# A change to a kernel

A Trainium2 kernel in raw Bass for eight cores. Each change is traced through the code before it is run; then its result is given, and at the end why.

## The inputs

From the reference program:

~~~python
D_MODEL = 1024
BATCH = 1
SEQ = 512
DEPTH = 1
GDN_HEADS = 4
GDN_DK = 64
GDN_DV = 64
GDN_CONV = 4
GDN_CHUNK = 64
MOBA_HEADS = 4
MOBA_HD = 64
MOBA_BLOCK = 256
MOBA_TOPK = 3
MOBA_QCHUNK = 32
MLA_HEADS = 4
MLA_Q_LORA = 192
MLA_KV_LORA = 128
MLA_NOPE = 64
MLA_ROPE = 32
MLA_V = 64
MLA_QBLOCK = 128
ROPE_THETA = 10000.0
S5_GROUP = 16
S5_GROUPS = 16
S5_WIDTH = S5_GROUP * S5_GROUPS
S5_STATE = 64
D_FF = 2816
FFN_CONV = 3
EPS = 1e-6
GDN_W = GDN_HEADS * GDN_DV
MOBA_W = MOBA_HEADS * MOBA_HD
MLA_W = MLA_HEADS * MLA_V
D_MIX = GDN_W + MOBA_W + MLA_W + S5_WIDTH
SPLITS = (GDN_HEADS * GDN_DK, GDN_HEADS * GDN_DK, GDN_W, GDN_W, GDN_HEADS, GDN_HEADS,
          MOBA_W, MOBA_W, MOBA_W,
          MLA_Q_LORA, MLA_KV_LORA, MLA_ROPE,
          S5_WIDTH)
N_IN = sum(SPLITS)
kernel_name = 'hymba_style_hybrid_trunk'
~~~

The reference program's inputs, by name, type and shape, before any split over the cores:

~~~text
x: float32 [1, 512, 1024]
norm1_g: float32 [1, 1024]
w_in: float32 [1, 1024, 2408]
gdn_conv_w: float32 [1, 4, 768]
gdn_a_log: float32 [1, 4]
gdn_dt_bias: float32 [1, 4]
gdn_norm_g: float32 [1, 64]
mla_q_norm_g: float32 [1, 192]
mla_w_uq: float32 [1, 192, 384]
mla_kv_norm_g: float32 [1, 128]
mla_w_ukv: float32 [1, 128, 512]
s5_lam_re: float32 [1, 16, 64]
s5_lam_im: float32 [1, 16, 64]
s5_b_re: float32 [1, 16, 64, 16]
s5_b_im: float32 [1, 16, 64, 16]
s5_c_re: float32 [1, 16, 16, 64]
s5_c_im: float32 [1, 16, 16, 64]
s5_d: float32 [1, 16, 16]
s5_log_dt: float32 [1, 16]
s5_glu_w: float32 [1, 256, 256]
s5_glu_b: float32 [1, 256]
w_out: float32 [1, 1024, 1024]
norm2_g: float32 [1, 1024]
ffn_w_up: float32 [1, 1024, 5632]
ffn_conv_w: float32 [1, 3, 5632]
ffn_w_down: float32 [1, 2816, 1024]
final_norm_g: float32 [1024]
~~~

## The kernel

This version passes the check below. Parts that the changes do not touch are left out, as marked.

~~~python
import math
from contextlib import ExitStack
import numpy as np
import concourse.bass as bass
from concourse import mybir
F32 = mybir.dt.float32
BF16 = mybir.dt.bfloat16
ALU = mybir.AluOpType
ACT = mybir.ActivationFunctionType
AX = mybir.AxisListType
CORES = 8
RING = 3
STRIP = 64
P = 128
L = 512
OWN = L // CORES
HALO = 2
WIN = OWN + HALO
W0 = L - WIN
PAD = WIN
D = 1024
KD = D // P
H = 4
HD = 64
PAIRS = H // 2
CH = 64
NCH = L // CH
QC = 2
QT = QC * CH
CONV = 4
QW = QT + CONV
LEVELS = 6
QLORA, KVLORA, ROPE, MLA_QK = 192, 128, 32, 96
G, GW, NS = 16, 16, 64
ST = G * NS // P
PROBS = 3
BLK = 4
DFF = 2816
JF = DFF // P
UPG = JF // 2
EPS = 1e-6
BIG = 1e30
ROUND = 1.5 * 2.0 ** 23
TWO_PI = (6.28125, 1.9350051879882812e-3, 3.0199159819567529e-7)
A_Q, A_K, A_V, A_Z, A_A, A_B, M_Q, M_K, M_V, C_Q, C_KV, C_KR, S_U = (
    0, 256, 512, 768, 1024, 1028, 1032, 1288, 1544, 1800, 1992, 2120, 2152)
MIX_ORDER = [0, 1, 6, 7, 2, 3, 4, 5]
WEAVE = """
m1.0.1 bt gkk.1 lt0 m2.0.1 lt1 uA:4 gkq.1 uA m1.0.2 lt2 gv.1 lt3 krope.0 uB:2 m2.0.2 uB:2 m1.1.0 uB:2
m1.0.3 uB:2 m1.1.1 z.0 su m2.0.3 m2.1.1 z.1 mk0:2 m1.0.4 horner.0 m1.1.2 mk0:2 m2.0.4 mk0:1 m2.1.2 mk0:2
m1.0.5 mk0:1 m1.1.3 cq m2.0.5 css m2.1.3 bu.0 yt.0 kvss m1.1.4 bu.1 zm:1 guw.0 zm:1 m2.1.4 zm:1 gpt.0 zm m1.1.5 scan.0 rec.0.0 mk1:2
m2.1.5 scan.1 rec.0.1 mk1:1 yt.1 scan.2 mk1:1 rec.0.2 mk1:1 cqn.0 guw.1 rec.0.3 mk1:1 rec.0.4 mk1:2 rec.0.5 mlaq gpt.1 y.0 rec.0.6 gelu.0 mlak0 rec.1.0
mlak1 rec.1.1 kcopy.0 glu.0 glu.1 mlavA gws.0 rec.1.2 mlavB gfin.0 rec.1.3 gout.0 score.0 rec.1.4 gfac.0
score.1 rec.1.5 gouT.0 score.2 diag.0 rec.1.6 out.2 gws.1 out.3 gfin.1 gout.1 gfac.1
pt.0 diag.1 score.3 out.0 pt.1 pv.0 gouT.1 diag.2 score.4 out.1 pt.2 pv.1 diag.3 score.5
pt.3 pv.2 diag.4 score.6 out.4 pt.4 pv.3 diag.5 score.7 out.5
pt.5 pv.4 diag.6 pt.6 pv.5 diag.7 pt.7 pv.6 out.6 pv.7 out.7
"""
CONSTS = [("ident", P), ("zeros", HALO), ("istack", CH), ("blockones", P), ("dmask", CH), ("level", LEVELS * CH),
          ("selbc", 2 * P), ("seltok", 16), ("scanmask", L), ("steps", P), ("ropec", L), ("ropes", L), ("bmask", 2),
          ("mask", L)]
CO, _at = {}, 0
for _n, _w in CONSTS:
    CO[_n] = _at
    _at += _w
CONST_COLS = _at
VECS = [("n1", KD), ("n2", KD), ("conv", CONV * 6), ("qn", 2), ("kvn", 1), ("glub", 2), ("sd", 2), ("gn", 1), ("lre", ST),
        ("lim", ST), ("ldt", ST), ("dtb", 1), ("alog", 1), ("sign", 1), ("taps", 3 * 2 * JF), ("b", 2 * ST * GW), ("c", 2 * ST * GW)]
VO, _at = {}, 0
for _n, _w in VECS:
    VO[_n] = _at
    _at += _w
VEC_COLS = _at
UNIT = 4 * D
IN_UNITS = 6
U_TOK, U_LATE = 2, 5
U_OUT0 = IN_UNITS
U_FFN0 = U_OUT0 + 2
DPU = 4
DOWNS = -(-JF // DPU)
FFN_ORDER = [("up", 0), ("up", 1)]
for _n in range(DOWNS):
    FFN_ORDER += [("up", _g) for _g in (2 * _n + 2, 2 * _n + 3) if _g < UPG] + [("down", _n)]
UNITS = U_FFN0 + len(FFN_ORDER)
WARM = 3
WUQ, WUKV, WGLU = 2 * D, 3 * D, 3 * D + 512
def constants(core):
    c = np.zeros((P, CONST_COLS), np.float32)
    def put(name, a):
        c[:a.shape[0], CO[name]:CO[name] + a.shape[1]] = a
    r = np.arange(P)
    j, i = r[:, None] % CH, np.arange(CH)[None, :]
    put("ident", np.eye(P, dtype=np.float32))
    put("istack", (j == i).astype(np.float32))
    put("blockones", (r[:, None] // HD == r[None, :] // HD).astype(np.float32))
    put("dmask", np.where(i >= j, 0.0, -BIG).astype(np.float32))
    for l in range(LEVELS):
        s = 1 << l
        m = (j > i) & (i // (2 * s) == j // (2 * s)) & (i // s != j // s)
        c[:, CO["level"] + CH * l:CO["level"] + CH * (l + 1)] = m
    for p in range(PAIRS):
        for a in range(2):
            h = 2 * p + a
            for base in (0, 32):
                c[base + h, CO["selbc"] + P * p + HD * a:CO["selbc"] + P * p + HD * (a + 1)] = 1.0
            for q in range(4):
                c[32 * q + h, CO["seltok"] + 8 * a + 2 * q + p] = 1.0
    put("scanmask", np.broadcast_to((np.arange(L) % CH != 0).astype(np.float32), (P, L)))
    put("steps", np.broadcast_to(np.arange(P, 0, -1).astype(np.float32), (P, P)))
    start = OWN * (core + 1) - L
    freq = np.float32(10000.0) ** (-np.arange(0, ROPE, 2, dtype=np.float32) / np.float32(ROPE))
    ang = np.maximum(np.arange(start, start + L), 0).astype(np.float32)[None, :] * freq.astype(np.float32)[:, None]
    cos, sin = np.cos(ang).astype(np.float32), np.sin(ang).astype(np.float32)
    put("ropec", np.tile(np.concatenate([cos, cos]), (4, 1)))
    put("ropes", np.tile(np.concatenate([-sin, sin]), (4, 1)))
    put("bmask", (r[:, None] // NS == np.arange(2)[None, :]).astype(np.float32))
    key, query = np.arange(L)[None, :], (W0 + np.arange(WIN))[:, None]
    real = (key + start >= 0) | (query + start < 0)
    put("mask", np.where((key <= query) & real, 0.0, -BIG).astype(np.float32))
    return c
def vectors(a):
    v = np.zeros((P, VEC_COLS), np.float32)
    def put(name, arr, row=0, col=0):
        v[row:row + arr.shape[0], VO[name] + col:VO[name] + col + arr.shape[1]] = arr
# ... lines 125 to 132 left out
    put("gn", np.tile(a["gdn_norm_g"][0][:, None], (2, 1)))
# ... lines 134 to 139 left out
    put("sign", -np.ones((H, 1), np.float32), row=96)
    put("taps", a["ffn_conv_w"][0].reshape(3 * 2 * JF, P).T)
    for r, name in enumerate(("s5_b_re", "s5_b_im")):
        b = a[name][0].reshape(ST, 2, NS, GW).transpose(1, 2, 0, 3).reshape(P, ST * GW)
        put("b", b, col=ST * GW * r)
    for r, name in enumerate(("s5_c_re", "s5_c_im")):
        b = a[name][0].reshape(ST, 2, GW, NS).transpose(1, 3, 0, 2).reshape(P, ST * GW)
        put("c", b, col=ST * GW * r)
    return v
def weight_units(a):
    w_in, u = a["w_in"][0], np.zeros((UNITS, P, UNIT), np.float32)
    def cols(at, n, width=P):
        t = np.zeros((KD, P, width), np.float32)
        t[:, :, :n] = w_in[:, at:at + n].reshape(KD, P, n)
        return t.transpose(1, 0, 2).reshape(P, KD * width)
# ... lines 155 to 161 left out
    both = np.concatenate([w_in[:, M_V:M_V + 256], w_in[:, S_U:S_U + 256]], 1)
    u[U_TOK] = both.reshape(KD, P, 512).transpose(1, 0, 2).reshape(P, UNIT)
    u[3] = np.concatenate(half(M_K) + half(S_U), 1)
    u[4] = np.concatenate(half(A_Z) + half(M_Q), 1)
# ... lines 166 to 175 left out
    for n in range(2):
        u[U_OUT0 + n] = out[4 * n:4 * n + 4].transpose(1, 0, 2).reshape(P, UNIT)
    up = a["ffn_w_up"][0].reshape(KD, P, 2, UPG, 256)
    up = up.transpose(3, 1, 0, 2, 4).reshape(UPG, P, UNIT)
    down = np.zeros((DPU * DOWNS, P, D), np.float32)
    down[:JF] = a["ffn_w_down"][0].reshape(JF, P, D)
    down = down.reshape(-1, DPU, P, D).transpose(0, 2, 1, 3).reshape(-1, P, UNIT)
    for i, (part, n) in enumerate(FFN_ORDER):
        u[U_FFN0 + i] = (up if part == "up" else down)[n]
    return u
_INS = ["x", "norm1_g", "w_in", "gdn_conv_w", "gdn_a_log", "gdn_dt_bias", "gdn_norm_g", "mla_q_norm_g",
# ... lines 187 to 189 left out
def hybrid_core(nc, a):
    ctx = ExitStack()
    with ctx:
        def sb(name, shape, dt=F32):
            return ctx.enter_context(nc.sbuf_tensor(name, shape, dt))
        def sem(name):
            return ctx.enter_context(nc.semaphore(name))
        def sems(name):
            return [sem(f"{name}{p}") for p in range(PAIRS)]
        const = sb("const", [P, CONST_COLS])
        vec = sb("vec", [P, VEC_COLS])
        ring = sb("ring", [P, RING, UNIT])
        hT = sb("hT", [P, KD, PAD + L])
        rstd = sb("rstd", [P, L])
# ... lines 204 to 217 left out
        GDN = 4 * 2 * L + 3 * L + 2 * 2 * QT
# ... lines 219 to 234 left out
        BC = 2 * ST * 2 * GW
# ... lines 236 to 256 left out
        conv = [magz[:].rearrange("p s t -> p (s t)")[:, 4 * OWN * b:4 * OWN * b + 4 * OWN].rearrange("p (m t) -> p m t", m=4)
                for b in range(2)]
        g_all = gkv[:].rearrange("p j t -> p (j t)")[:, 0:JF * OWN].rearrange("p (j t) -> p j t", j=JF)
        rstd_row = gate[:, 0, :]
        def frame(k, first=0, n=L):
            return hT[:, k, PAD + first:PAD + first + n]
        blocks_of, stack_of = [], []
        for p in range(PAIRS):
# ... lines 265 to 271 left out
            BLOCKED = at
# ... lines 273 to 280 left out
            s["vnew"] = gk[p][:, 2 * QT:3 * QT].rearrange("p (c v) -> p c v", c=QC)
            blocks_of.append(b)
            stack_of.append(s)
        k0_raw = stack_of[0]["U"].rearrange("p c i -> p (c i)")
        rA, rB = (mov[0:4].rearrange("p b n -> p (b n)")[:, L * n:L * n + L] for n in range(2))
        gate_arg, gate_log = (mov[0:100].rearrange("p b n -> p (b n)")[64:100, L * n:L * n + L] for n in range(2))
        rC, rD = (utok[0:4].rearrange("p b n -> p (b n)")[:, L * n:L * n + L] for n in range(2))
        squares = s5buf[:, 0:KD * L].rearrange("p (k t) -> p k t", k=KD)
        power = s5buf[:, 0:S5T].rearrange("p (r s t) -> p r s t", r=2, s=ST)
        tmp = s5buf[:, S5T:S5T + 4 * ST * WIN]
        prod = tmp.rearrange("p (m s t) -> p m s t", m=4, s=ST)
        zprod = tmp[:, 0:4 * L].rearrange("p (m s b c) -> p m s b c", m=4, s=ST // 2, b=BLK)
        rotated = s5buf[:, 0:2 * ST * WIN].rearrange("p (r n) -> p r n", r=2)
        apart = s5buf[:, 2 * ST * WIN:3 * ST * WIN].rearrange("p (f m t) -> p f m t", f=2, m=4)
        rot4 = rotated.rearrange("p r (s t) -> p r s t", s=ST)
        late = hT[:].rearrange("p k t -> p (k t)")
        k96 = late[0:MLA_QK, 0:H * L].rearrange("p (h t) -> p h t", h=H)
        mlav = late[:, H * L:H * L + D].rearrange("p (b n) -> p b n", b=BLK)
        prob = [late[0:WIN, H * L + D + L * b:H * L + D + L * b + L] for b in range(PROBS)]
        ropet = utok[:].rearrange("p b n -> p (b n)").rearrange("p (m t) -> p m t", m=2)
        x2T = utok[:].rearrange("p b n -> p (b n)")[:, 0:KD * WIN].rearrange("p (k t) -> p k t", k=KD)
        junk = mov[:].rearrange("p b n -> p (b n)")
        x2_squares = junk[:, 0:KD * WIN].rearrange("p (k t) -> p k t", k=KD)
        gain = rstd
        swapped = mix[0:32].rearrange("p k t -> p (k t)")[:, 0:L]
        y_sb = gkv[:].rearrange("p j t -> p (j t)")[:, JF * OWN:JF * OWN + L]
        slots = [[ring[:, r, :]] for r in range(RING)] + [[late[:, 0:UNIT]], [rot[:], s5w[:, 0:2 * D]]]
        slots += [[arena[:, UNIT * n:UNIT * n + UNIT]] for n in range(4)]
        S_FRAME, S_S5, S_GDN, S_S5BUF = RING, RING + 1, RING + 2, RING + 5
        FFN_SLOTS = [S_S5, S_S5BUF, U_LATE % RING, S_GDN, S_GDN + 1, S_GDN + 2, U_OUT0 % RING, S_FRAME,
                     (U_OUT0 + 1) % RING]
        ps = ctx.enter_context(nc.psum_tensor("ps", [P, 8 * L], F32))
        def bank(b, n=L, at=0):
            return ps[:, b * L + at:b * L + at + n]
        both_parts = ps[:, 4 * L:8 * L].rearrange("p (h q c a i) -> p h q c a i", h=2, q=PAIRS, c=NCH // 2, a=2)
        beta_k = utok[:].rearrange("p b n -> p (b n)").rearrange("p (c a i) -> p c a i", c=NCH, a=2)
        YT = ps[0:CH, 2 * L:4 * L].rearrange("p (c n) -> p c n", c=NCH)
        WB = ps[:, 2 * L:4 * L]
        s_x = [sem(f"frame_loaded{k}") for k in range(KD)]
        s_const, s_vec, s_win, s_gain, s_store = (sem(n) for n in (
            "constants_loaded", "vectors_loaded", "window_loaded", "gain_loaded", "stored"))
        slot_loaded = [sem(f"weights_loaded{s}") for s in range(RING + 6)]
        first_loaded = [sem(f"first_tile_loaded{m}") for m in range(3)]
        tile_done = sem("tile_in_psum")
        side_done, side_used = ({n: sem(f"{n}_{what}") for n in ("qss", "tok")} for what in ("in_psum", "used"))
        tile_used = [sem(f"tile_used{b}") for b in range(2)]
        act_step, dve_step, pool_step = sem("scalar_step"), sem("vector_step"), sem("pool_step")
        cleared, identity_set, blocks_clear, pad_clear, masks16 = (sem(n) for n in (
            "constants_set", "identity_set", "blocks_cleared", "pad_cleared", "bf16_masks_ready"))
        s_n1, sq_ready, sq_added, gained, raw_used, rms_ps, rstd_ready, h_ready, k0_conv = (sem(n) for n in (
            "gain1_loaded", "squares", "squares_added", "frame_times_gain", "unnormed_used", "square_sums", "rstd_ready",
            "h_ready", "k0_convolved"))
        conv0, silu_done, row_act, row_dve = (sem(n) for n in (
            "conv_first_tap", "silu_done", "rows_by_scalar", "rows_by_vector"))
        qsq, q_ready = sem("q_squares"), sem("q_normed")
        pre_ps, pre_act, pre_dve, late_ps, late_act, late_dve = (sems(n) for n in (
            "operands_in_psum", "operands_by_scalar", "operands_by_vector", "outputs_in_psum", "outputs_by_scalar",
            "outputs_by_vector"))
        K_NORMED, DECAY_ARG, BETA_K, LT_DONE, KW_KD_DONE, ATT_DONE, BETA_V = range(1, 8)
        K_SUMS, GAMMA, BETA, KK, KQ, V_TOKENS = range(1, 7)
        K_SQUARES, K_FACTOR, G_LAST, G_EXP, K_HALF, K_BLOCKS, DECAY = range(1, 8)
        U_W, W_T, TRANSITIONS, W_STATE, O_PS, O_T = range(1, 7)
        U_DONE, W_DONE, WT_DONE, PT_DONE, O_SQUARES, O_FACTOR = range(1, 7)
        V_NEW, O_SUMS, O_HALF, O_NORMED, MIXED = range(1, 6)
        GATE_LOGS, GAMMAS, LAST_LESS_GAMMA, BETA_DECAY = range(1, 5)
        qd_ready, vbd_ready, m1_ps, m1_ready, x_ready, yt_ps, invT_ready, m2_ps, kv_ps, state_ready = (sems(n) for n in (
            "qd_blocks", "v_blocks", "m1_ps", "m1_ready", "inverse", "inverse_transposed", "inverse_blocks", "m2_ps",
            "state_ps", "state_ready"))
        z_ready = sem("z_silu_ready")
        (s5_act, s5_dve, mag_ready, rot_ready, power_ready, bbd_ready, ct_ready, z_ps, z_used, zred_ready,
         bu_ps, rot_prod, rot_sum, apart_ready, unrot, xs_ready, y_ps, yd_ready, gelu_ready, glu_ps, glu_sig, s5mix,
         magz_ready, scanned) = (sem(n) for n in (
            "s5_by_scalar", "s5_by_vector", "decay_powers", "rotations", "powers", "b_blocks", "c_blocks",
            "block_states_ps", "block_states_used", "block_states", "bu_ps", "rotated_products",
            "rotated_sums", "inputs_apart", "unrotated_products", "states_ready", "y_ps", "y_plus_d", "gelu", "glu_ps",
            "glu_gate", "s5_mixed", "scan_decay", "states_scanned"))
        (cq_fac, kv_fac, cq_ready, kv_ready, q_copied, krot, kcopy) = (
            sem(n) for n in ("cq_factor", "ckv_factor", "cq_normed", "ckv_normed", "mla_q_copied", "rope_key",
                             "rope_key_copied"))
        sc_ps, sc_max, p_exp, diag_ready, pT_ps, pT_ready, pv_done, attmix = (sem(n) for n in (
            "scores", "scores_max", "prob_exp", "norm_diagonal", "prob_transposed", "probT_ready", "pv_done",
            "attention_mixed"))
        out_done, x2_ready, x2_sq, h2_ready = (sem(n) for n in ("out_product", "x2_ready", "x2_squares", "h2_ready"))
        up_done, up_scaled, up_tap, up_mid, up_conv, up_silu, g_ready, row_ps, row_ready, down_done = (
            sem(n) for n in ("up_in_psum", "up_scaled", "up_first_tap", "up_second_tap", "up_conv_done", "up_silu", "g_ready",
                             "norm_row_ps", "norm_row_ready", "down_done"))
        x3_sq, x3_sum, x3_fac, y_ready = (sem(n) for n in ("x3_squares", "x3_sums", "x3_factor", "out_ready"))
        def C(name, w=None, lo=0, hi=P, off=0):
            return const[lo:hi, CO[name] + off:CO[name] + off + (w or dict(CONSTS)[name])]
        def V(name, col=0, n=1, lo=0, hi=P):
            return vec[lo:hi, VO[name] + col:VO[name] + col + n]
        ident, istack = C("ident"), C("istack")
        S = lambda k: s5p[:, k, :]
        def blocks(t, c):
            return t[:, c].rearrange("p a i -> p (a i)")
        def flat(t):
            return t.rearrange("p c i -> p (c i)")
        def half(t, e):
            return t[HD * e:HD * e + HD]
        def ps3(b, n=NCH, at=0):
            return bank(b, n * CH, at).rearrange("p (c i) -> p c i", c=n)
        PARTS = {n: 8 for n in ("misc", "k0", "v0", "k1", "v1", "ckv", "mk0", "mk1", "mvA", "mvB", "uA", "uB")}
        PARTS.update(q=2, su=2, zm=4, cq=2)
        SUB = {"misc": (0, 0), "k0": (0, 1), "v0": (0, 2), "k1": (0, 3), "v1": (1, 0), "q": (1, 1), "ckv": (1, 3),
               "mk0": (3, 0), "mk1": (3, 1), "su": (3, 2), "zm": (4, 0), "cq": (5, 0)}
        SILU = ["k0", "v0", "q", "k1", "v1"]
        SIDE = {"qss": 2, "tok": 3}
        def done(name):
            return (side_done[name], 1) if name in SIDE else (tile_done, TN[name] + 1)
        def used(name):
            return (side_used[name], 1) if name in SIDE else (tile_used[TN[name] % 2], TN[name] // 2 + 1)
        def tile_bank(name):
            return SIDE[name] if name in SIDE else TN[name] % 2
        slot_of = [u % RING if u < U_FFN0 else FFN_SLOTS[(u - U_FFN0) % len(FFN_SLOTS)] for u in range(UNITS)]
        turn = [slot_of[:u + 1].count(slot_of[u]) for u in range(UNITS)]
        def loaded(u):
            return slot_loaded[slot_of[u]], 16 * len(slots[slot_of[u]]) * turn[u]
        def slot(u):
            return slots[slot_of[u]][0]
        def weights_at(u, at, n):
            pieces = slots[slot_of[u]]
            piece, at = divmod(at, UNIT // len(pieces))
            return pieces[piece][:, at:at + n]
        def tile(name):
            return [("proj", (name, i)) for i in range(PARTS.get(name, 1))] + [("evac", name)]
        def planned(text):
            steps, parts = [], {}
            for word in text.split():
                name, _, n = word.partition(":")
                step, *args = name.split(".")
                if args:
                    args = tuple(int(x) for x in args)
                    steps.append((step, args[0] if len(args) == 1 else args))
                    continue
                first, whole = parts.get(name, 0), PARTS.get(name, 1)
                parts[name] = min(first + int(n or whole), whole)
                steps += [("proj", (name, i)) for i in range(first, parts[name])]
                if parts[name] == whole:
                    steps.append(("evac", name))
            return steps
        ORDER = [("rms", 0)] + tile("misc")[:8] + [("s5coef", 0), ("rmssum", 0), ("evac", "misc"), ("norm", 0), ("rows", 0)]
        ORDER += tile("k0") + [("rows", 1)] + tile("v0") + [("rows", 2), ("s5tab", 0)] + tile("q")
        ORDER += [("rows", 3), ("silu", "k0"), ("silu", "v0"), ("silu", "q"), ("identity", 0)] + tile("k1") + tile("tok")
        ORDER += [("s5bar", 0)] + tile("v1")[:4] + [("gnorm", 0)] + tile("v1")[4:6] + tile("qss")[:1] + tile("v1")[6:]
        ORDER += [("gates", 0), ("evac", "qss"), ("s5mag", 0)] + tile("ckv")[:5]
        ORDER += [("gkk", 0)] + tile("ckv")[5:] + [("silu", "k1"), ("silu", "v1")] + tile("mvA")[:3] + [("gkq", 0)]
        ORDER += tile("mvA")[3:] + [("gv", 0), ("s5pow", 0), ("gnorm", 1)] + tile("mvB")[:3] + [("m1", (0, 0))] + tile("mvB")[3:5]
        ORDER += [("gates", 1)] + tile("mvB")[5:]
        ORDER += planned(WEAVE)
        OUTS = [arg for step, arg in ORDER if step == "out"]
        TILES = [arg for step, arg in ORDER if step == "evac" and arg not in SIDE]
        TN = {n: i for i, n in enumerate(TILES)}
        UNIT_FREE = {0: [done("k1")], 1: [done("ckv")], 2: [done("uB")], 3: [done("mk1")], 4: [done("zm")],
                     5: [done("mlavB"), (glu_ps, 2)]}
        for n in range(2):
            UNIT_FREE[U_OUT0 + n] = [(out_done, max(i + 1 + (i == KD - 1) for i, k in enumerate(OUTS) if k // 4 == n))]
        for i, (part, n) in enumerate(FFN_ORDER):
            UNIT_FREE[U_FFN0 + i] = [(up_done if part == "up" else down_done, n + 1)]
        def slot_free(u):
            if turn[u] > 1:
                return UNIT_FREE[max(v for v in range(u) if slot_of[v] == slot_of[u])]
            first = {S_FRAME: [(pv_done, 2 * H)], S_S5: [(y_ps, 1)], S_S5BUF: [(y_ps, 1)]}
            first.update({S_GDN + n: [(late_dve[p], MIXED) for p in range(1 if n == 0 else PAIRS)] for n in range(3)})
            return first.get(slot_of[u], [])
        def head_of(u):
            return u // H, u % H
        SCALE = (HD ** -0.5, MLA_QK ** -0.5)
        wide_free = {}
        last = None
        count = [0, 0]
        for step, arg in ORDER:
            key = (step, arg)
            if step == "m1" and arg[1] or step == "yt":
                p = arg if step == "yt" else arg[0]
                wide_free[key] = last
                count[p] += 2
                last = (invT_ready[p], count[p])
            elif step == "guw":
                wide_free[key] = last
                last = (late_act[arg], W_DONE)
            elif step == "gpt":
                wide_free[key] = last
                last = (late_act[arg], PT_DONE)
        block = ctx.enter_context(nc.Block())
        @block.sync
        def _(sp):
            sp.dma_start(n1[:], a["vectors"][:, 0:KD]).then_inc(s_n1, 16)
            for k in range(KD):
                sp.dma_start(frame(k), a["frame"][k]).then_inc(s_x[k], 16)
                if k == 0:
                    sp.dma_start(slot(0)[:, 0:D], a["weights"][0][:, 0:D]).then_inc(first_loaded[0], 16)
            sp.dma_start(vec[:], a["vectors"]).then_inc(s_vec, 16)
            for m in range(1, 3):
                sp.dma_start(slot(0)[:, D * m:D * m + D], a["weights"][0][:, D * m:D * m + D]).then_inc(first_loaded[m], 16)
            sp.dma_start(const[:], a["constants"]).then_inc(s_const, 16)
            sp.dma_start(slot(0)[:, 3 * D:], a["weights"][0][:, 3 * D:]).then_inc(loaded(0)[0], 16)
            for u in range(1, UNITS):
                for s, n in slot_free(u):
                    sp.wait_ge(s, n)
                if u == U_FFN0:
                    sp.wait_ge(*used("mlaq"))
                    sp.dma_start(x2T.rearrange("p k t -> p (k t)"), a["window"]).then_inc(s_win, 16)
                pieces = slots[slot_of[u]]
                n = UNIT // len(pieces)
                for i, piece in enumerate(pieces):
                    m = n if u < UNITS - 1 else min(n, D * (JF - DPU * (DOWNS - 1)) - n * i)
                    if m > 0:
                        sp.dma_start(piece[:, 0:m], a["weights"][u][:, n * i:n * i + m]).then_inc(loaded(u)[0], 16)
                if u == U_FFN0 + len(FFN_SLOTS):
                    sp.wait_ge(kv_ready, 1)
                    for hf in range(2):
                        sp.dma_start(gain[OWN * hf:OWN * hf + OWN, :],
                                     a["gain"][:, L * hf:L * hf + L].broadcast_to([OWN, L])).then_inc(s_gain, 16)
            sp.wait_ge(y_ready, 1)
            for hf in range(2):
                sp.dma_start(a["out"][:, L * hf:L * hf + L], y_sb[OWN * hf:OWN * hf + OWN, :]).then_inc(s_store, 16)
            sp.wait_ge(s_store, 32)
        @block.tensor
        def _(pe):
            def mm(out, lhsT, rhs, start=True, stop=True):
                return pe.matmul(out, lhsT, rhs, start=start, stop=stop)
            def strips(out, lhsT, rhs, start=True, stop=True):
                for at in range(0, lhsT.shape[-1], STRIP):
                    ins = mm(out[at:at + STRIP], lhsT[:, at:at + STRIP], rhs, start, stop)
                return ins
            def weights_of(name):
                if name in ("misc", "k0", "v0"):
                    pe.wait_ge(first_loaded[SUB[name][1]], 16)
                elif name in SUB:
                    pe.wait_ge(*loaded(SUB[name][0]))
                elif name in ("mvA", "mvB", "uA", "uB"):
                    pe.wait_ge(*loaded(U_TOK))
            def project(name, i):
                b, ins = tile_bank(name), None
                if i == 0:
                    weights_of(name)
                    if name not in SIDE and TN[name] >= 2:
                        pe.wait_ge(*used(TILES[TN[name] - 2]))
                if name in ("misc", "k0", "v0", "k1", "v1", "ckv", "mk0", "mk1"):
                    u, sub = SUB[name]
                    if name == "misc":
                        pe.wait_ge(gained, i + 1)
                    if name == "v0":
                        pe.wait_ge(h_ready, i + 1)
                    ins = mm(bank(b), slot(u)[:, D * sub + P * i:D * sub + P * i + P], frame(i), i == 0, i == KD - 1)
                    if name == "k0" and i < KD - 1:
                        ins.then_inc(raw_used, 1)
                elif name in ("mvA", "mvB", "uA", "uB"):
# ... lines 529 to 532 left out
                    for k in (k0, k0 + 1):
                        ins = mm(bank(b, 256, 256 * (m % 2)), frame(k, first, P),
                                 slot(U_TOK)[:, 512 * k + col:512 * k + col + 256], k == 0, k == KD - 1)
                elif name in ("q", "su", "zm", "cq"):
                    u, sub = SUB[name]
                    n, m_rows = (QW, P) if name == "q" else (WIN, QLORA - P if name == "cq" and i else P)
                    for k in range(KD):
                        w = slot(u)[:, D * (sub + i) + P * k:D * (sub + i) + P * k + m_rows]
                        ins = strips(bank(b, n, n * i)[0:m_rows], w, frame(k, L - n, n), k == 0, k == KD - 1)
                elif name == "qss":
# ... lines 543 to 569 left out
                elif name == "mlaq":
                    pe.wait_ge(cq_ready, 2)
                    for m in range(4):
                        w = slot(U_LATE)[:, WUQ + P * m:WUQ + P * m + P]
                        w1 = slot(U_LATE)[0:64, WUQ + 512 + P * m:WUQ + 512 + P * m + P]
                        strips(bank(b, WIN, WIN * m), w, cq[:, 0], True, False)
                        ins = strips(bank(b, WIN, WIN * m), w1, cq[0:64, 1], False, True)
                elif name in ("mlak0", "mlak1"):
                    pe.wait_ge(kv_ready, 1)
                    m = WUKV + P * int(name[-1])
                    ins = mm(bank(b), slot(U_LATE)[:, m:m + P], ckv[:])
                else:
                    for m in range(2):
                        t = 2 * (name == "mlavB") + m
                        ins = mm(bank(b, 256, 256 * m), ckv[:, P * t:P * t + P],
                                 slot(U_LATE)[:, WUKV + 256:WUKV + 512])
                if i == PARTS.get(name, 1) - 1:
                    ins.then_inc(done(name)[0], 1)
            def inverse_transposed(p, l, key):
                s = stack_of[p]
                pe.wait_ge(x_ready[p], l + 1)
                if wide_free[key]:
                    pe.wait_ge(*wide_free[key])
                for c in range(NCH):
                    ins = pe.transpose(YT[:, c, :], s["X"][:, c], ident)
                ins.then_inc(yt_ps[p], 1)
            def col(p, c, w=CH, at=0):
                return bank(4 + p, w, at + w * c)
            mixed = {6: (s5mix, 1), 7: (s5mix, 2), 0: (late_dve[0], MIXED), 1: (late_dve[1], MIXED)}
            mixed.update({2 + pr: (attmix, pr + 1) for pr in range(4)})
            for step, arg in ORDER:
# ... lines 601 to 758 left out
                elif step == "glu" and arg == 0:
                    pe.wait_ge(gelu_ready, 2)
                    pe.wait_ge(*loaded(U_LATE))
                    for f in range(2):
                        w = slot(U_LATE)[:, WGLU + P * f:WGLU + P * f + P]
                        w1 = slot(U_LATE)[:, WGLU + 256 + P * f:WGLU + 256 + P * f + P]
                        strips(bank(7, WIN, WIN * f), w, su[:, 0], True, False)
                        strips(bank(7, WIN, WIN * f), w1, su[:, 1], False, True).then_inc(glu_ps, 1)
                elif step == "out":
# ... lines 768 to 770 left out
                    pe.wait_ge(*mixed[k])
                    pe.wait_ge(*loaded(U_OUT0 + arg // 4))
                    for m in range(KD):
                        w = slot(U_OUT0 + arg // 4)[:, D * (arg % 4) + P * m:D * (arg % 4) + P * m + P]
                        ins = strips(bank(2 + m // 4, WIN, WIN * (m % 4)), w, mix[:, k],
                                     arg == OUTS[0] and m % 4 == 0, arg == OUTS[-1] and m % 4 == 3)
# ... lines 777 to 794 left out
                    if m == 0:
                        r = slice(HD * (h % 2), HD * (h % 2) + HD)
                        q_, k_ = moq[r, h // 2], mok[r, h // 2]
                    else:
                        q_, k_ = q96[:, h], k96[:, h]
                    mm(bank(6 + u % 2)[0:WIN], q_, k_, True, False)
                    mm(bank(6 + u % 2)[0:WIN], ident16[:], mask16[:], False, True).then_inc(sc_ps, 1)
                elif step == "pt":
                    u = arg
                    pe.wait_ge(diag_ready, u + 1)
                    if u == 0:
                        pe.wait_ge(*used(TILES[-2]))
                        pe.wait_ge(*used(TILES[-1]))
                    else:
                        pe.wait_ge(pT_ready, u)
                    for k in range(BLK):
                        ins = strips(bank(0, WIN, WIN * k), prob[u % PROBS][:, P * k:P * k + P], diag[:, u % PROBS])
                    ins.then_inc(pT_ps, 1)
                elif step == "pv":
                    u = arg
                    m, h = head_of(u)
                    e, pr = h % 2, u // 2
                    pe.wait_ge(pT_ready, u + 1)
                    if u == 0:
                        pe.wait_ge(*used("mvB"))
                    if u == H:
                        pe.wait_ge(*used("mlavB"))
                    if pr and e == 0:
                        pe.wait_ge(attmix, pr)
                    v_ = mov if m == 0 else mlav
                    out = bank(1, WIN)[HD * e:HD * e + HD]
                    for k in range(BLK):
                        ins = mm(out, v_[:, k, HD * h:HD * h + HD], probT[:, u % 2, k], k == 0, k == BLK - 1)
                    ins.then_inc(pv_done, 1)
            pe.wait_ge(h2_ready, 2)
            def up_group(g, u):
                pe.wait_ge(*loaded(u))
                if g == 1:
                    pe.wait_ge(x2_sq, 1)
                    for k in range(KD):
                        ins = mm(bank(6, WIN), ones[:], x2_squares[:, k], k == 0, k == KD - 1)
                    ins.then_inc(row_ps, 1)
                if g >= 2:
                    pe.wait_ge(up_scaled, g - 1)
                for m in range(4):
                    for k in range(KD):
                        ins = strips(bank(4 + g % 2, WIN, WIN * m), weights_at(u, L * k + P * m, P), h2T[:, k],
                                     k == 0, k == KD - 1)
                ins.then_inc(up_done, 1)
            def halves(lhsT, rhs, start, stop):
                for hf in range(2):
                    ins = mm(bank(0)[OWN * hf:OWN * hf + OWN], lhsT, rhs[hf], start, stop)
                return ins
            def down_part(n, u):
                pe.wait_ge(*loaded(u))
                if n == 0:
                    for k in range(4):
                        for hf in range(2):
                            mm(bank(0, P, P * k)[OWN * hf:OWN * hf + OWN], x2T[:, 4 * hf + k, HALO:WIN], ident, k == 0, False)
                for j in range(DPU * n, min(DPU * n + DPU, JF)):
                    if j % 2 == 0:
                        pe.wait_ge(g_ready, j // 2 + 1)
                    ins = halves(g_all[:, j], [weights_at(u, D * (j % DPU) + L * hf, L) for hf in range(2)], False,
                                 j == JF - 1)
                ins.then_inc(down_done, 1)
            for i, (part, n) in enumerate(FFN_ORDER):
                (up_group if part == "up" else down_part)(n, U_FFN0 + i)
            pe.wait_ge(x3_sq, 1)
            for hf in range(2):
                ins = mm(bank(1, 1)[OWN * hf:OWN * hf + OWN], istack, stat[:, 2:3])
            ins.then_inc(x3_sum, 1)
        @block.scalar
        def _(act):
            chain_n = [0]
            def link(ins):
                chain_n[0] += 1
                ins.then_inc(act_step, 1)
                act.wait_ge(act_step, chain_n[0])
            def use_ln_exp():
                act.preload_act_table_set("natural_log_exp_and_others")
            use_ln_exp()
            act.wait_ge(cleared, 5)
            def inverse_blocks(p):
                for e in range(2):
                    act.activation(half(blocks_of[p]["Y"], e)[:, :, e, :], YT[:, :, CH * e:CH * e + CH],
                                   ACT.Copy).then_inc(invT_ready[p], 1)
            conv_n, mask_done = 0, False
            for step, arg in ORDER:
                if step == "s5coef":
                    act.wait_ge(s_vec, 16)
                    act.activation(S(2), V("ldt", n=ST), ACT.Exp).then_inc(s5_act, 1)
                    act.wait_ge(s5_dve, 1)
                    act.activation(S(9), S(3), ACT.Exp).then_inc(s5_act, 1)
# ... lines 888 to 907 left out
                elif step == "evac":
                    name = arg
                    b = tile_bank(name)
                    if name == "misc":
                        continue
                    if name not in ("qss", "tok", "k0"):
                        act.wait_ge(*done(name))
# ... lines 915 to 1108 left out
            def tile_of(g, m):
                return m // 2 * JF + 2 * g + m % 2
            for g in range(UPG):
                act.wait_ge(up_scaled, g + 1)
                if g >= 2:
                    act.wait_ge(g_ready, g - 1)
                for m in range(4):
                    act.activation(conv[g % 2][:, m], up_sb[g % 2][:, m, HALO:WIN], ACT.Copy,
                                   scale=V("taps", 2 * 2 * JF + tile_of(g, m))).then_inc(up_tap, 1)
                act.wait_ge(up_conv, 4 * g + 2)
                act.activation(conv[g % 2][:, 0:2], conv[g % 2][:, 0:2], ACT.Silu).then_inc(up_silu, 1)
            use_ln_exp()
            act.wait_ge(down_done, DOWNS)
            act.activation(junk[:, 0:L], bank(0), ACT.Square, accum_out=stat[:, 2:3]).then_inc(x3_sq, 1)
            act.wait_ge(x3_sum, 1)
# ... lines 1124 to 1126 left out
        def _(dve):
            chain_n = [0]
            def link(ins):
                chain_n[0] += 1
                ins.then_inc(dve_step, 1)
                dve.wait_ge(dve_step, chain_n[0])
            def taps(dst, b, at, col, name):
                for tap, back in ((2, 1), (1, 2), (0, 3)):
                    n = dst.shape[1]
                    skip = max(0, back - at)
                    src = k0_raw[:, 0:n - skip] if name == "k0" else bank(b, n - skip, at + skip - back)
                    ins = dve.scalar_tensor_tensor(dst[:, skip:], src,
                                                   V("conv", 6 * tap + col), dst[:, skip:], ALU.mult, ALU.add)
                    if back < 3:
                        link(ins)
                return ins
            def tokc(q, p, e=None):
                v = tok[:] if e is None else tok[64 * e:64 * e + 64]
                return v[:, :, q, p:p + 1].broadcast_to([P if e is None else 64, NCH, CH])
            conv_n = 0
            for step, arg in ORDER:
                if step == "s5coef":
                    dve.wait_ge(s_vec, 16)
                    dve.tensor_scalar(S(0), V("lre", n=ST), -1e-4, None, ALU.min)
                    link(dve.tensor_copy(S(1), V("lim", n=ST)))
                    dve.wait_ge(s5_act, 1)
# ... lines 1153 to 1157 left out
                    for part in TWO_PI:
                        link(dve.scalar_tensor_tensor(S(6), S(5), -part, src, ALU.mult, ALU.add))
                        src = S(6)
                    link(dve.tensor_scalar(S(6), S(6), math.pi, -math.pi, ALU.min, ALU.max))
                    link(dve.scalar_tensor_tensor(S(16), S(6), -1.0, S(6), ALU.mult, ALU.max))
                    dve.tensor_scalar(S(16), S(16), -1.0, math.pi / 2, ALU.mult, ALU.add).then_inc(s5_dve, 1)
# ... lines 1164 to 1269 left out
                elif step == "gates":
# ... lines 1271 to 1278 left out
                    dve.scalar_tensor_tensor(s["DT"], s["DT"], 0.0, C("dmask").unsqueeze(1).broadcast_to([P, NCH, CH]),
                                             ALU.min, ALU.add).then_inc(pre_dve[p], 1)
                    dve.wait_ge(pre_dve[p], K_NORMED)
                    dve.wait_ge(pre_ps[p], BETA)
# ... lines 1283 to 1363 left out
                elif step == "z":
# ... lines 1365 to 1367 left out
                    mine = slice(ST // 2 * arg, ST // 2 * arg + ST // 2)
                    for m, (zi, bi) in enumerate(((0, 0), (1, 1), (0, 1), (1, 0))):
                        z = bank(6 + zi).rearrange("p (s b c) -> p s b c", s=ST // 2, b=BLK)
                        coef = bbd[:, bi, mine].rearrange("p s g c -> p s (g c)").unsqueeze(2).broadcast_to(
# ... lines 1372 to 1378 left out
                elif step == "bu":
# ... lines 1380 to 1383 left out
                    bu = [bank(6 + r, ST // 2 * WIN).rearrange("p (s t) -> p s t", t=WIN) for r in range(2)]
                    for m, (r, t) in enumerate(((0, rotc), (1, rots), (0, rots), (1, rotc))):
                        ins = dve.tensor_tensor(prod[:, m, mine], bu[r], t[:, mine, 0:WIN], ALU.mult)
                    ins.then_inc(rot_prod, 1)
# ... lines 1388 to 1442 left out
            for g in range(UPG):
# ... lines 1444 to 1447 left out
                for tap, tap_sem, out_sem in ((1, up_tap, up_mid), (0, up_mid, up_conv)):
                    for m in range(4):
                        dve.wait_ge(tap_sem, 4 * g + (4 if tap else m + 1))
                        t = conv[g % 2][:, m]
                        dve.scalar_tensor_tensor(t, up_sb[g % 2][:, m, tap:tap + OWN],
                                                 V("taps", 2 * JF * tap + m // 2 * JF + 2 * g + m % 2), t, ALU.mult,
                                                 ALU.add).then_inc(out_sem, 1)
                dve.wait_ge(up_conv, 4 * g + 4)
# ... lines 1456 to 1464 left out
            def link(ins):
                chain_n[0] += 1
                ins.then_inc(pool_step, 1)
                pool.wait_ge(pool_step, chain_n[0])
            def copy(out, src):
                return pool.tensor_scalar(out, src, 1.0, 0.0, ALU.mult, ALU.add)
# ... lines 1471 to 1580 left out
def kernel(**inputs):
# ... lines 1582 to 1585 left out
    nc = _bacc.Bacc("TRN2", target_bir_lowering=False, num_devices=1)
    shared = {"weights": weight_units(a), "vectors": vectors(a), "gain": _np.ascontiguousarray(a["final_norm_g"][None, :])}
    x = _np.concatenate([_np.zeros((L - OWN, D), _np.float32), a["x"][0]])
    maps = []
    for core in range(CORES):
        frame = x[OWN * core:OWN * core + L]
        maps.append(dict(shared, frame=_np.ascontiguousarray(frame.T.reshape(KD, P, L)),
                         window=_np.ascontiguousarray(frame[W0:].T.reshape(KD, P, WIN).transpose(1, 0, 2).reshape(P, KD * WIN)),
                         constants=constants(core)))
    aps = {n: nc.dram_tensor(n, arr.shape, F32, kind="ExternalInput").ap() for n, arr in maps[0].items()}
    aps["out"] = nc.dram_tensor("out", (OWN, D), F32, kind="ExternalOutput").ap()
# ... lines 1597 to 1600 left out
~~~

## The check

Each version is built for the chip and then run in the instruction-level simulator with its race detector on. The run must end, and the outputs must be finite and agree with the reference within bounds. A version can fail by a data race, a semaphore race, a deadlock, NaN or inf, wrong values, a read of memory that it has not written, or a refusal by the build. The simulator fills memory that was never written with NaN and refuses most reads of bytes that still belong to an earlier tile. The race detector takes semaphore waits and drains, with what follows from them, as order. Queue order serves between TensorE's matmuls and transposes, except in the row-tile case below; on another engine it does not order a compute instruction's write after an earlier compute instruction's read, whatever the distance. It also counts as data races, when nothing orders them, two engines on one PSUM bank and 32-partition quadrant, reads included; two matmuls from different row tiles of one tiling mode into one bank and quadrant; and two Pool instructions in which different Q7 cores both read or both write the same 16 partitions, the cores being counted from each operand's start partition. A wait on an engine's compute instruction covers its earlier compute instructions. Most reads of SBUF or PSUM bytes last written under another tensor's name are refused, padding included.

## Change 1, to the kernel above

~~~diff
--- before.py
+++ after.py
@@ -83,6 +83,8 @@
     FFN_ORDER += [("up", _g) for _g in (2 * _n + 2, 2 * _n + 3) if _g < UPG] + [("down", _n)]
 UNITS = U_FFN0 + len(FFN_ORDER)
 WARM = 3
+PART = D
+AHEAD = 2
 WUQ, WUKV, WGLU = 2 * D, 3 * D, 3 * D + 512
 def constants(core):
     c = np.zeros((P, CONST_COLS), np.float32)
@@ -393,8 +395,9 @@
             return SIDE[name] if name in SIDE else TN[name] % 2
         slot_of = [u % RING if u < U_FFN0 else FFN_SLOTS[(u - U_FFN0) % len(FFN_SLOTS)] for u in range(UNITS)]
         turn = [slot_of[:u + 1].count(slot_of[u]) for u in range(UNITS)]
+        transfers = [1 if u < U_FFN0 else UNIT // PART if u < UNITS - 1 else JF - DPU * (DOWNS - 1) for u in range(UNITS)]
         def loaded(u):
-            return slot_loaded[slot_of[u]], 16 * len(slots[slot_of[u]]) * turn[u]
+            return slot_loaded[slot_of[u]], 16 * sum(transfers[v] for v in range(u + 1) if slot_of[v] == slot_of[u])
         def slot(u):
             return slots[slot_of[u]][0]
         def weights_at(u, at, n):
@@ -474,18 +477,22 @@
                 sp.dma_start(slot(0)[:, D * m:D * m + D], a["weights"][0][:, D * m:D * m + D]).then_inc(first_loaded[m], 16)
             sp.dma_start(const[:], a["constants"]).then_inc(s_const, 16)
             sp.dma_start(slot(0)[:, 3 * D:], a["weights"][0][:, 3 * D:]).then_inc(loaded(0)[0], 16)
+            sent = []
             for u in range(1, UNITS):
                 for s, n in slot_free(u):
                     sp.wait_ge(s, n)
                 if u == U_FFN0:
                     sp.wait_ge(*used("mlaq"))
                     sp.dma_start(x2T.rearrange("p k t -> p (k t)"), a["window"]).then_inc(s_win, 16)
-                pieces = slots[slot_of[u]]
-                n = UNIT // len(pieces)
-                for i, piece in enumerate(pieces):
-                    m = n if u < UNITS - 1 else min(n, D * (JF - DPU * (DOWNS - 1)) - n * i)
-                    if m > 0:
-                        sp.dma_start(piece[:, 0:m], a["weights"][u][:, n * i:n * i + m]).then_inc(loaded(u)[0], 16)
+                if u < U_FFN0:
+                    sp.dma_start(slot(u), a["weights"][u]).then_inc(loaded(u)[0], 16)
+                    continue
+                landed, whole = loaded(u)
+                for n in range(transfers[u]):
+                    if len(sent) >= AHEAD:
+                        sp.wait_ge(*sent[-AHEAD])
+                    sp.dma_start(weights_at(u, PART * n, PART), a["weights"][u][:, PART * n:PART * n + PART]).then_inc(landed, 16)
+                    sent.append((landed, whole - 16 * (transfers[u] - 1 - n)))
                 if u == U_FFN0 + len(FFN_SLOTS):
                     sp.wait_ge(kv_ready, 1)
                     for hf in range(2):
~~~

### Trace

1. The diff, hunk by hunk.
 - Constants: adds `PART = D` (1024 columns) and `AHEAD = 2`.
 - `transfers` and `loaded(u)`: a list of DMA counts per unit. The threshold becomes 16 times the transfers into that slot up to unit u. Touches the `slot_loaded[...]` semaphores (per slot) and every PE wait on `loaded(u)`.
 - Sync queue: adds `sent = []`. Units 1 to 7 stay whole. Units from `U_FFN0` go out as 1024-column pieces through `weights_at`, each adding 16 to the slot's semaphore. Before each piece stands a wait on the entry two back in `sent`. `if u < U_FFN0: ... continue` is new.

2. Unit and slot numbers. JF = 22, UPG = 11, DOWNS = 6. `FFN_ORDER` holds 2 + 4·3 + 2 + 1 = 17 entries, so U_FFN0 = 8, UNITS = 25 and the last unit is 24. `FFN_SLOTS` = [4, 8, 2, 5, 6, 7, 0, 3, 1]. Units 8 to 16 take those in order, and units 17 to 24 take 4, 8, 2, 5, 6, 7, 0, 3.

3. Do `transfers` and the DMAs issued agree? Units 0 to 7 give 1 each. Unit 0's `loaded(0)[0]` is incremented once, by the `3 * D:` DMA; its first three parts go to `first_loaded`. Units 8 to 23 give 4096/1024 = 4. Unit 24 gives 22 − 20 = 2. Slot 0 carries units 0, 3, 6, 14, 23, with thresholds 16, 32, 48, 112, 176, and increments 16, 16, 16, 64, 64. They match. Slot 3 carries unit 15 (64) and unit 24 (96), increments 64 and 32. Slot 4 carries unit 8 (64) and unit 17 (128). The final counts agree, so no PE wait is unreachable or low.

4. Do the pieces land on the right bytes? In slot 4, `divmod(1024 * n, 2048)` gives piece 0 at 0 and 1024 (`rot`), then piece 1 at 0 and 1024 (`s5w`). No part crosses a piece boundary. In a one-piece slot, the offsets are 0, 1024, 2048, 3072. The DRAM side uses `PART * n:PART * n + PART`, the same columns. Unit 24 brings 2048 columns, and `down_part(5, 24)` reads j = 20 and 21 at D·0 and D·1 with halves of 512: columns 0 to 2047. All are written.

5. Are the frees before overwriting kept? The loop `for s, n in slot_free(u): sp.wait_ge(s, n)` still stands before the first piece of each unit, and all pieces of that unit follow on the same issuing queue. The inner `n` is rebound by the later `for n in range(transfers[u])`, and nothing uses the old one. The `used("mlaq")` wait and the window DMA remain ahead of unit 8's pieces. `slots[...]` for units 1 to 7 are ring slots with one piece, so `slot(u)` is the whole unit.

6. Does the `continue` skip the gain load? The condition is `u == U_FFN0 + len(FFN_SLOTS)` = 17, which is not below 8, so it is reached after unit 17's last piece. It keeps its own wait and semaphore.

7. Can the new waits block for ever? Each names a DMA already issued on this queue, and every such DMA adds 16 unconditionally. For unit 8: whole = 64, the entries are 64 − 16·3 = 16, then 32, 48, 64. Each is reached by the named piece together with those before it. No cycle comes from this.

8. Can a new wait be met by another increment than the one it names? First trip, unit 8, slot 4's semaphore at 0:
 - n = 0: `sent` is empty, so the piece is issued; entry 16.
 - n = 1: the length is 1, so there is no wait; issued, entry 32.
 - n = 2: `sp.wait_ge(*sent[-AHEAD])` is `sent[-2]` = (slot 4 semaphore, 16).
 At that point pieces 0 and 1 are both in flight, and both do `.then_inc(landed, 16)` on the same semaphore. Nothing stands between their issues. A value of 16 can come from piece 0, from piece 1, or from a mixture of engine increments of both.

9. Does issue order on SP's queue settle step 8? The Trainium skill's DMA page says completion is not FIFO per issuing engine, and that with two DMAs in flight on one semaphore a wait for the earlier count can pass on increments of the later one; it asks for one semaphore per slot in flight. Queue order therefore does not close it. Column ranges differ between the pieces, so the bytes themselves do not conflict, but the wait's meaning is still undetermined.

10. Middle and last trips. At unit 8, n = 3: the wait is for 32, with piece 2 just issued and piece 1 possibly pending. Since the wait for 16 did not establish which piece landed, pieces 0, 1 and 2 can supply 32. At unit 9, n = 0: `sent[-2]` is unit 8's third entry, 48, while its fourth piece is in flight on the same semaphore. At unit 9, n = 1: the wait is for 64, the whole of slot 4's total, which is unambiguous. At unit 24, n = 1: `sent[-2]` is unit 23's last, 176, a full total. So two or three waits per four-piece unit are ambiguous, beginning at unit 8, on every schedule because the code itself issues both pieces before waiting.

11. How do the unchanged waits on shared counts differ? For slot 4 the earlier code sent two DMAs and waited only for 32, the total of both. `s_gain` and `s_store` are likewise waited at 32, the store wait being printed. `s_x` has one semaphore per frame tile. Each ring semaphore's next unit is issued only after `slot_free`, which depends on PE work that itself waited for the former total. None of those is a partial threshold with a sibling in flight, so step 8's situation is new.

12. Could the partial wait lead PE to read early? PE waits for `loaded(u)`, the total of every piece sent to that slot so far. The next unit into the slot waits for `up_done` or `down_done` of the former one. The total can only be reached when all have landed, so weights are complete and the values stay right. No SBUF data race arises from the new pieces.

13. Weighing. Slices, totals, frees and the gain load close, and neither a deadlock nor wrong numbers is in sight. What remains is certain on every schedule: at unit 8's third piece, SP waits for 16 on a semaphore that two unordered DMAs raise. The check names a wait that different increments can meet as a semaphore race. The forecast is that it is reported there, with the small reserve that the detector might credit order among DMAs of one queue.

Verdict before the run: it fails with a semaphore race (chance of passing: 12 in 100).

### Result

The version failed with a semaphore race.

~~~text
SemaphoreRace: SP (I-85) waits for semaphore $117 weights_loaded4 >= 16, which can be met by SP (I-82) (incremented it to 16) and also by SP (I-83) (incremented it to 32): on hardware the wait may pass after either.
~~~

## Trying a fix

Step 8 found this fault: `weights_loaded4` >= 16 in I-85 is the wait on `sent[-AHEAD]` before unit 8's third piece; I-82 (to 16) and I-83 (to 32) are its first two. The two pieces in flight need separate semaphores, also at step 10's later partial waits.

~~~diff
--- before.py
+++ after.py
@@ -322,5 +322,6 @@
         s_const, s_vec, s_win, s_gain, s_store = (sem(n) for n in (
             "constants_loaded", "vectors_loaded", "window_loaded", "gain_loaded", "stored"))
-        slot_loaded = [sem(f"weights_loaded{s}") for s in range(RING + 6)]
+        slot_loaded = [sem(f"weights_loaded{s}") for s in range(RING)]
+        piece_landed = [sem(f"piece_landed{q}") for q in range(AHEAD)]
         first_loaded = [sem(f"first_tile_loaded{m}") for m in range(3)]
         tile_done = sem("tile_in_psum")
@@ -399,4 +400,7 @@
         def loaded(u):
             return slot_loaded[slot_of[u]], 16 * sum(transfers[v] for v in range(u + 1) if slot_of[v] == slot_of[u])
+        def pieces_loaded(u):
+            total = sum(transfers[U_FFN0:u + 1])
+            return [(piece_landed[q], 16 * ((total - q + AHEAD - 1) // AHEAD)) for q in range(AHEAD)]
         def slot(u):
             return slots[slot_of[u]][0]
@@ -488,10 +492,10 @@
                     sp.dma_start(slot(u), a["weights"][u]).then_inc(loaded(u)[0], 16)
                     continue
-                landed, whole = loaded(u)
                 for n in range(transfers[u]):
+                    landed = piece_landed[len(sent) % AHEAD]
                     if len(sent) >= AHEAD:
                         sp.wait_ge(*sent[-AHEAD])
                     sp.dma_start(weights_at(u, PART * n, PART), a["weights"][u][:, PART * n:PART * n + PART]).then_inc(landed, 16)
-                    sent.append((landed, whole - 16 * (transfers[u] - 1 - n)))
+                    sent.append((landed, 16 * (len(sent) // AHEAD + 1)))
                 if u == U_FFN0 + len(FFN_SLOTS):
                     sp.wait_ge(kv_ready, 1)
@@ -836,5 +840,6 @@
             pe.wait_ge(h2_ready, 2)
             def up_group(g, u):
-                pe.wait_ge(*loaded(u))
+                for s, n in pieces_loaded(u):
+                    pe.wait_ge(s, n)
                 if g == 1:
                     pe.wait_ge(x2_sq, 1)
@@ -854,5 +859,6 @@
                 return ins
             def down_part(n, u):
-                pe.wait_ge(*loaded(u))
+                for s, count in pieces_loaded(u):
+                    pe.wait_ge(s, count)
                 if n == 0:
                     for k in range(4):
~~~

Piece k and piece k + 2 share a semaphore, and SP waits for the former before issuing the latter, so every threshold has one meaning. TensorE waits on both; later increments follow the counted ones. The 66 pieces give 33 per semaphore, ending at 528. Semaphores fall by four. The risks are a left-out line that calls `loaded` for a late unit, or a limit on counts; neither seems likely. Chance of passing: 90 in 100.

The patched version passed the check.

The run confirms that with `piece_landed` alternating by piece, each wait on `sent[-AHEAD]` has one meaning; it was not run on a chip. The patch cures the fault and gives up neither the 1024-column pieces nor two in flight. TensorE's counts now span all slots. Neither risk named came true: no left-out line broke on `loaded`, and 528 was accepted. The printed `s_store` wait needs no mending: 32 is its full total.

## Why change 1 failed

Two DMAs in flight on one semaphore leave a partial count undetermined, whatever their issue order on one queue; the Trainium skill's DMA page gives this rule. Before the change SP never waited on weight DMAs, and TensorE waited for the full totals in `loaded(u)`.

On a chip the early wait would only let SP issue somewhat sooner: it guards no bytes. By the code, only the checker objects (not run).

The trace in hindsight. The forecast was right. Step 8 decided it, with step 9 closing the appeal to queue order.

Step 10 holds in "two or three waits per four-piece unit", counted by the unit being issued: unit 8 has two waits on partial counts, and each of units 9 to 23 has three. Unit 24, with two pieces, has one more, for 160.

Step 11 is false in "waited only for 32": the earlier `loaded(u)` also gave 64 for unit 17, the second unit in slot 4. That too is a full total, so its conclusion stands.

Step 12 is false in "The next unit into the slot waits for `up_done` or `down_done` of the former one": unit 10 waits for `done("mlavB")` and `(glu_ps, 2)`, units 14 and 16 for `out_done`. Its conclusion about full totals stands.

The result settles the reserve in step 13: the detector gives the increments of these two DMAs of one queue, I-82 and I-83, no order for this wait. The pass of the patched version agrees with the transfer counts of step 3, with steps 4 to 6 and with the conclusion of step 12: no second fault stood behind the first. No deciding step rested on left-out lines.

To carry over. When a change splits a DMA into pieces and waits for a piece by a partial count, look at every increment of the same semaphore that the wait does not count. Such an increment is safe if it is ordered after the wait, or after the increments that the wait counts, as in the patch, where SP waits for piece k before it issues piece k + 2. If it is ordered after neither, the wait is a race: count every piece that can be in flight, or give each piece in flight its own semaphore.
